# A change to a kernel

A Trainium2 kernel in raw Bass. Each change is traced through the code before it is run; then its result is given, and at the end why.

## The inputs

From the reference program:

~~~python
D_MODEL = 2048
BATCH = 1
SEQ = 256
DEPTH = 1
PLE_DIM = 256
MIX_WIDTH = D_MODEL
HG_KEY = 128
HG_VAL = 128
HG_WIDTH = MIX_WIDTH // 2
HG_HEADS = HG_WIDTH // HG_KEY
ATT_HEAD_DIM = 128
ATT_WIDTH = MIX_WIDTH - HG_WIDTH
ATT_HEADS = ATT_WIDTH // ATT_HEAD_DIM
DILATED_BRANCHES = ((128, 1), (512, 4), (2048, 16))
ATT_BLOCK = 128
CHUNK = 64
D_FF = 5632
CONV_WIDTH = 3
EPS = 1e-6
IN_SIZES = (HG_WIDTH, HG_WIDTH, HG_WIDTH, HG_WIDTH, ATT_WIDTH, ATT_WIDTH, ATT_WIDTH)
IN_COLS = sum(IN_SIZES)
MEM_LEN = 256
HEAD_DIM = 128
N_CONV_GROUPS = 4
CONV_W = N_CONV_GROUPS * HEAD_DIM
CONV_K = 31
N_FOX_HEADS = 8
FOX_W = N_FOX_HEADS * HEAD_DIM
N_MEM_HEADS = 4
MEM_W = N_MEM_HEADS * HEAD_DIM
MIX_W = CONV_W + FOX_W + MEM_W
Q_BLOCK = 128
FORGET_BIAS_INIT = 2.0
D_IN = 3 * CONV_W + 4 * FOX_W + N_FOX_HEADS + 2 * MEM_W
_drawn_inputs = setup_inputs
def setup_inputs(seed=0):
    out = dict(first_inputs(seed))
    for name, value in second_inputs(seed + 1).items():
        if name != "x":
            out[name + "_2"] = value
    return out
def setup_inputs(seed=0):
    import zlib
    import numpy as np
    out = dict(_drawn_inputs(seed))
    spreads = {}
    factors = {'conv_b': 3.489,
     'mem_2': 3.391,
     'norm_g_2': 4.972,
     'mem_norm_g_2': 8.0,
     'b_f_2': 64.0,
     'conv_b_2': 39.043,
     'conv_ln_g_2': 42.152,
     'conv_ln_b_2': 171.871,
     'w_mem_kv_2': 3.228}
    for name, (base, spread) in spreads.items():
        noise = np.random.default_rng([zlib.crc32(name.encode()), seed]).standard_normal(out[name].shape)
        drawn = base * np.exp(spread * noise) if base else spread * noise
        out[name] = __import__('jax').numpy.asarray(drawn.astype(out[name].dtype))
    for name, factor in factors.items():
        out[name] = (out[name] * factor).astype(out[name].dtype)
    return out
~~~

## The kernel

This version passes the check below. Parts that the changes do not touch are left out, as marked.

~~~python
from contextlib import ExitStack
import numpy as np
import concourse.bass as bass
from concourse import mybir
F32 = mybir.dt.float32
F32R = mybir.dt.float32r
BF16 = mybir.dt.bfloat16
U8 = mybir.dt.uint8
ALU = mybir.AluOpType
ACT = mybir.ActivationFunctionType
AX_X = mybir.AxisListType.X
P = 128
T = 256
D = 2048
KT = D // P
# ... lines 16 to 20 left out
FT = FF // P
DOWN_CELLS = 11
BW = KT * P
NS = 4
# ... lines 25 to 28 left out
FOX_ROWS = 2 * PARTS * HEADS
QUARTERS = 4
# ... lines 31 to 35 left out
G_UP, U_UP = 80, 80
G_DOWN, U_DOWN = 168, 168
G_PE = 232
# ... lines 39 to 58 left out
class Chain:
    def __init__(self, eng, sem):
        self.eng, self.sem, self.base, self.j = eng, sem, 0, 0
    def link(self, ins):
        self.j += 1
        ins.then_inc(self.sem, 1)
        self.eng.wait_ge(self.sem, self.base + self.j)
# ... lines 66 to 71 left out
def build(nc, a, out):
    with ExitStack() as ctx:
        def sem(name):
            return ctx.enter_context(nc.semaphore(name))
# ... lines 76 to 93 left out
        ident = sb("ident", [P, P])
        ones = sb("ones", [P, P])
# ... lines 96 to 99 left out
        rstd = sb("rstd", [P, T])
        acc = sb("acc", [P, T])
        cols = sb("cols", [P, 32])
        dummy = sb("dummy", [P, 2])
        eps = sb("eps", [P, 1])
        conv_at = at[0]
        lmask = sb("lmask", [P, LEVELS, 2 * P], U8)
        mult = sb("mult", [P, 3 * P], BF16)
# ... lines 108 to 116 left out
        KB = 1024
# ... lines 118 to 168 left out
        xs_p = act_a[:, 8:10, :]
# ... lines 170 to 199 left out
        fs = work2("fs", [P, 4 * P])
# ... lines 201 to 212 left out
        sq4 = work2("sq4", [P, 2, T])
        sq3 = sq4[:, 0, :]
        y_parts = (slice(0, 4), slice(4, 8), slice(8, 10), slice(10, 12), slice(12, 14), slice(14, 16))
        out_parts = (slice(0, 2), slice(2, 4), slice(4, 8), slice(8, 12), slice(12, 14), slice(14, 16))
        h4 = over("h4", a_at, 0, [P, KT, T])
        o_out = over("o_out", a_at, 16 * KB, [P, KT, T])
        assert at[0] <= nc.sbuf_top, at[0] - nc.sbuf_top
        ps = ctx.enter_context(nc.psum_tensor("ps", [P, 2, 2 * T], F32))
        ps_lev = ctx.enter_context(nc.psum_tensor("ps_lev", [P, 2, 2, T], F32))
        ps_sc = ctx.enter_context(nc.psum_tensor("ps_sc", [P, 2 * T], F32))
        ps_t = ctx.enter_context(nc.psum_tensor("ps_t", [P, 2 * T], F32))
        bank_a = ctx.enter_context(nc.psum_tensor("bank_a", [P, 2 * T], F32))
        ps_a, ps_cross = bank_a[:, 0:T], bank_a[:, T:T + P]
        bank_b = ctx.enter_context(nc.psum_tensor("bank_b", [P, 2 * T], F32))
        ps_b = bank_b[:, 0:T]
# ... lines 228 to 231 left out
        whole_outputs = [ps_lev[:, 0, 0, :], ps_lev[:, 1, 0, :], ps_sc[:, 0:T], ps_t[:, 0:T]]
        pair_banks = [*wide_banks, ps_sc[:, :], ps_t[:, :], bank_b[:, :], ps[:, 0, :], ps[:, 1, :]]
        S = {}
        def s(name):
            if name not in S:
                S[name] = sem(name)
            return S[name]
        once = {name: (kind, n + 1) for kind, names in (
            ("summed", ("x_summed", "mixed_summed", "h1_summed", "mem_summed", "y_summed", "h3_summed", "uc_summed",
                        "usq_summed", "h4_summed")),
            ("mean_square", ("uc_ms",)),
# ... lines 243 to 249 stand in the diff
            return s(kind), n
        steps = {name: (kind, n * count) for kind, count, names in (
            ("square_added", KT, ("mixed_acc", "y_acc", "h3_acc", "h4_acc")),
            ("gain_put", KT, ("mixed_gain", "y_gain", "h4_gain")),
            ("residual_made", QUARTERS, ("h1_made", "h2_made")),
            ("tile_high", KT, ("xs_mem_hi", "xs_u_hi")),
            ("quarter_squared", QUARTERS, ("x_squared", "h1_sq")),
        ) for n, name in enumerate(names)}
        def step(name, n):
            kind, before = steps[name]
            return s(kind), n + before
# ... lines 261 to 263 left out
        vector_step, scalar_step, pool_step = sem("vector_step"), sem("scalar_step"), sem("pool_step")
# ... lines 265 to 267 left out
        def output_made(eng, g, o, last, before):
            eng.wait_ge(*((w_used, g + 1) if o == last else (part_made, before + o + 1)))
# ... lines 270 to 296 left out
        def _(sp):
# ... lines 298 to 312 left out
            for c in range(QUARTERS):
                part = cells_of(c)
                for g in range(2):
                    sp.dma_start(stage[:, g, part], a["w_a"][g][:, part]).then_inc(first_landed(g, c)[0], 16)
# ... lines 317 to 319 left out
            for dst, name in ((ident, "ident"), (ones, "ones"), (mult, "mult"), (bias_att, "bias_att"),
# ... lines 321 to 330 left out
            for c in range(2 * QUARTERS):
                load(G_OUT + NS + c, a["w_a"][G_OUT + NS + c], (G_OUT + NS + c) % NS)
                if c >= QUARTERS:
                    part = x_part(c - QUARTERS)
                    sp.dma_start(x_in[:, part], a["xT"][:, part]).then_inc(s("x_back"), 16)
# ... lines 336 to 342 left out
            load_run(G_DOWN + 4, G_PE - G_DOWN - 4, a["w_down"][4:])
            for j in range(G_AHEAD - G_PE):
                load(G_PE + j, a["w_b"][j], (G_PE + j) % NS)
            sp.wait_ge(w_hi, G_PG + 1)
            sp.dma_start(ahead[:, :], a["w_b"][G_AHEAD - G_PE]).then_inc(w_landed[G_AHEAD % NS], 16)
            load_run(G_AHEAD + 1, G_CONV + 3 - G_AHEAD, a["w_b"][G_AHEAD + 1 - G_PE:])
# ... lines 349 to 352 left out
            load_run(G_CONV + 4, N_BLOCKS - G_CONV - 4, a["w_b"][G_CONV + 4 - G_PE:])
            for n, part in enumerate(out_parts):
                sp.wait_ge(s("o_ready"), n + 1)
                sp.dma_start(out[:, part, :], o_out[:, part, :]).then_inc(s("out_done"), 16)
            sp.wait_ge(s("out_done"), len(out_parts) * 16)
        @block.scalar
        def _(act):
            chain = Chain(act, scalar_step)
            link = chain.link
            def ahead_hi():
                act.wait_ge(w_landed[G_AHEAD % NS], 16 * (G_AHEAD // NS + 1))
                act.wait_ge(w_used, G_AHEAD - NS + 1)
                act.activation(whi[:, G_AHEAD % NS, :], ahead[:, :], ACT.Copy).then_inc(w_hi, 1)
            def hi(start, i, per, j, cells=KT):
                slot = (start + j) % NS
                act.wait_ge(w_landed[slot], i * (16 * per // NS) + 16 * ((start + j) // NS + 1))
                act.activation(whi[:, slot, 0:cells * P], stage[:, slot, 0:cells * P], ACT.Copy).then_inc(w_hi, 1)
            def evac(u, b, ahead=0, bank=None):
                act.wait_ge(w_used, u + ahead + 1)
                act.wait_ge(out_free, u + 1)
                act.activation(small[:, b, :], (ps[:, b, :] if bank is None else bank)[:, T:2 * T], ACT.Copy).then_inc(small_ready, 1)
            def inverse_root(t, waits, done):
                act.wait_ge(*waits)
                link(act.activation(t, t, ACT.Ln))
                act.activation(t, t, ACT.Exp, scale=-0.5).then_inc(done, 1)
            def ln_ahead():
                act.preload_act_table(ACT.Ln)
            def norm(t, name, sums):
                act.wait_ge(*event(name + "_summed"))
                link(act.activation(t, sums, ACT.Ln, scale=1.0 / D, bias=eps[:, 0:1]))
                act.activation(t, t, ACT.Exp, scale=-0.5).then_inc(event(name + "_norm")[0], 1)
            def split_hi(dst, src, done, scale=1.0):
                act.activation(dst, src, ACT.Copy, scale=scale).then_inc(step(done, 0)[0] if done in steps else s(done), 1)
# ... lines 386 to 388 left out
            act.activation(dummy[:, 1:2], dummy[:, 0:1], ACT.Copy).then_inc(small_ready, FIRST)
            ln_ahead()
            for c in range(QUARTERS):
# ... lines 392 to 394 left out
                act.activation(squares[:, quarter(c), :], h[:, quarter(c), :], ACT.Square).then_inc(step("x_squared", 0)[0], 1)
                act.wait_ge(s("xg"), (c + 1) * KT // QUARTERS)
                act.activation(act_a[:, quarter(c), 0:T], xg[:, quarter(c), :], ACT.Copy).then_inc(s("xs_x_hi"), 1)
            act.wait_ge(w_landed[3], 16)
            act.activation(whi[:, 3, :], stage[:, 3, :], ACT.Copy).then_inc(w_hi, FIRST + 1)
# ... lines 400 to 404 left out
            def attention_turned(n):
                wait(act, "p_turned", n + 1)
                act.activation(pT[:, :], ps_t[:, 0:3 * P], ACT.Copy).then_inc(s("pT_ready"), 1)
            def attention_out(n):
                wait(act, "att_out", n + 1)
                act.activation(xs_mix[:, bass.ds(HEADS + n, 1), 0:T], ps_b.unsqueeze(1), ACT.Copy).then_inc(s("att_hi"), 1)
            def recurrence_out(n):
                wait(act, "o_done", 2 * n + 2)
                act.activation(xs_mix[:, bass.ds(n, 1), 0:T], osb[:, :].unsqueeze(1), ACT.Copy).then_inc(s("o_hi"), 1)
            def tanh(e, x, lin, done, i, scale=1.0):
                wait(act, lin, i + 1)
                act.activation(e[:, :], x[:, :], ACT.Tanh, scale=scale).then_inc(s(done), 1)
            def turned(dst, ready, done, i):
                wait(act, ready, i + 1)
                act.activation(dst[:, :, :], ps_t[:, 0:T].rearrange("p (a b) -> p a b", a=2), ACT.Copy).then_inc(s(done), 1)
            def attention_exp(i):
                wait(act, "att_max", i + 1)
                act.activation(sm[:, 0:P], sm[:, 0:P], ACT.Exp, bias=cols[:, 2:3]).then_inc(s("att_exp"), 1)
                act.activation(sm[:, P:3 * P], sm[:, P:3 * P], ACT.Exp, bias=cols[:, 3:4]).then_inc(s("att_exp"), 1)
            def cross(i):
                wait(act, "lev_ready", i * 5 + 5)
                act.activation(sT[:, P:2 * P], ps_cross, ACT.Copy).then_inc(s("cross_ready"), 1)
            def recurrence_squared(i):
                wait(act, "hg_out", i + 1)
                act.activation(osq[:, :], ps_a, ACT.Square).then_inc(s("osq_ready"), 1)
# ... lines 430 to 479 left out
            def mixers_head(i, before, memory=True, behind=0):
# ... lines 481 to 483 left out
                tanh(ef, hfx, "hf_lin", "hf_tanh", i, scale=0.5)
# ... lines 485 to 526 left out
            ln_ahead()
# ... lines 528 to 532 left out
            ln_ahead()
            for j in range(4):
                act.wait_ge(w_used, U_OUT + j + 1)
                act.wait_ge(out_free, U_OUT + j + 1)
                act.activation(small[:, j % 2, :], out_banks[j][:, T:2 * T], ACT.Copy).then_inc(small_ready, 1)
# ... lines 538 to 543 left out
            norm(rstd[:, :], "mixed", ps_a)
            def split_h1(c):
                act.wait_ge(*step("h1_made", c + 1))
                for k in range(KT)[quarter(c)]:
                    split_hi(act_a[:, k, 0:T], h[:, k, :], "xs_u_hi", column("ln_ffn_pre", k))
            def square_h1(c):
                act.activation(mixed[:, quarter(c), :], h[:, quarter(c), :], ACT.Square).then_inc(step("h1_sq", 0)[0], 1)
# ... lines 551 to 555 left out
            ln_ahead()
            def first_tap(block, b):
                w = [vec[:, bass.ds(V["conv"] + 4 * block + c, 1)] for c in (2, 3)]
                act.wait_ge(s("up_ready"), block + 1)
                act.activation(cy[:, b, :], upb[:, b, 2:T + 2], ACT.Identity, scale=w[0], bias=w[1])\
                   .then_inc(s("tap_made"), 1)
            def split_gated(pair):
                act.wait_ge(s("gv_done"), pair + 1)
                act.activation(big[:, bass.ds(pair, 1), 0:T], cy[:, 1:2, :], ACT.Copy).then_inc(s("xs_g_hi"), 1)
            def mlp_pairs(i, first=False, last=False):
                for q in range(2):
                    u = U_UP + 4 * i + 2 * q
                    pair = 2 * i + q
                    if first and not q:
                        hi(G_UP, 0, 4, 3)
                        for n, bank in enumerate(wide_banks):
                            act.wait_ge(w_used, u + n + 1)
                            act.wait_ge(out_free, u + n + 1)
                            act.activation(small[:, n, :], bank[:, T:2 * T], ACT.Copy).then_inc(small_ready, 1)
                        evac(u + 2, 0)
                        hi(G_UP, 0, 4, 4)
                        norm(rstd[:, :], "h1", ps_b)
# ... lines 578 to 585 left out
                    else:
                        if not (isinstance(i, int) and i == 1 and not q):
                            evac(u, 0)
                        hi(G_UP, i, 4, 2 * q + 3, DOWN_CELLS if last and q else KT)
# ... lines 590 to 592 left out
                        hi(G_UP, i, 4, 2 * q + 4, DOWN_CELLS if last else KT)
# ... lines 594 to 600 left out
            with act.Fori(0, FT // 2 - 3) as n:
                mlp_pairs(n + 2)
            mlp_pairs(FT // 2 - 1, last=True)
            split_gated(FT - 1)
            def down_pair(i, first=False, last=False):
                for j in range(8):
                    if first and j == 2:
                        norm(acc[:, :], "mem", ps_sc[:, 0:T])
                    if j % 4 == 3:
# ... lines 610 to 617 stand in the diff
                    hi(G_DOWN, i, 8, j + 3, KT if last and j + 3 >= 8 else DOWN_CELLS)
            down_pair(0, first=True)
            with act.Fori(0, KT // 2 - 2) as n:
                down_pair(n + 1)
            act.wait_ge(s("p_in"), 16)
            for k in range(2):
                split_hi(xs_p[:, k, 0:T], p_raw[:, k, :], "xs_p_hi")
            down_pair(KT // 2 - 1, last=True)
            def keep(pairs):
                for p in pairs:
                    o = 2 * p + 1
                    output_made(act, G_PE + o // 8, o % 8, 7, o // 8 * 7)
                    act.activation(pe_out[:, 2 * p:2 * p + 2, :], pair_banks[p % len(pair_banks)].rearrange("p (a b) -> p a b", a=2),
                                   ACT.Copy).then_inc(s("pe_kept"), 1)
            def split_h2(n):
                act.wait_ge(*step("h2_made", n + 1))
                act.activation(xs_h[:, y_parts[n], 0:T], h[:, y_parts[n], :], ACT.Copy).then_inc(s("xs_h_hi"), 1)
            norm(rstd[:, :], "y", ps_a)
            hi(G_PE, 0, 0, 3)
# ... lines 637 to 640 left out
            hi(G_PE, 0, 0, 4)
# ... lines 642 to 645 left out
            act.activation(dummy[:, 0:1], rstd[:, 0:1], ACT.Sigmoid)
            def split_h3(k):
                act.wait_ge(s("h3_ready"), k + 1)
                act.activation(act_a[:, bass.ds(k, 1), 0:T], h[:, bass.ds(k, 1), :], ACT.Copy,
                               scale=column("norm_g_2", k)).then_inc(s("xs_n_hi"), 1)
# ... lines 651 to 666 left out
            ln_ahead()
            for n in range(GROUPS):
# ... lines 669 to 672 left out
                if n == 0:
                    norm(rstd[:, :], "h3", ps_b)
                else:
                    hi(G_CONV, 0, 0, 2 * n + 4)
                if n == GROUPS - 1:
                    act.wait_ge(*event("z_abs"))
                    act.activation(z1[:, :], z1[:, :], ACT.Exp, scale=-1.0).then_inc(event("z_exp")[0], 1)
                    act.wait_ge(*event("z_exp"))
                    act.activation(z1[:, :], z1[:, :], ACT.Ln, bias=1.0).then_inc(event("z_ln")[0], 1)
                act.wait_ge(s("cv_lin"), n + 1)
                act.activation(ce[:, :], cx[:, 1, :], ACT.Tanh, scale=0.5).then_inc(s("cv_sig"), 1)
                if n == 0:
                    hi(G_CONV, 0, 0, 4)
                    act.wait_ge(s("fox_in"), 3 * 16)
                    act.activation(wfg_hi, wfg[:, :, :], ACT.Copy).then_inc(event("wfg_split")[0], 1)
            def fox_turned(n):
                wait(act, "fp_turned", n + 1)
                act.activation(fpT[:, 0:3 * P], ps_t[:, 0:3 * P], ACT.Copy).then_inc(s("fpT_ready"), 1)
            def fox_out(n):
                wait(act, "fo_done", n + 1)
                act.activation(xs_y[:, bass.ds(GROUPS + n, 1), 0:T], fo[:, :].unsqueeze(1), ACT.Copy).then_inc(s("fo_hi"), 1)
            def tap_column(tap, k):
                return vec[:, bass.ds(V["taps"] + k * TAPS + tap, 1)]
            def first_taps():
                act.wait_ge(s("u_ready"), GROUPS)
                for k in range(GROUPS):
                    act.activation(uc[:, k, :], upad[:, k, 0:T], ACT.Identity, scale=tap_column(0, k),
                                   bias=column("conv_b_2", k)).then_inc(s("product_made"), 1)
            def tap_products(i, j):
# ... lines 702 to 704 left out
                for k in range(GROUPS):
                    act.activation(made[:, k:k + 1, :], upad[:, k:k + 1, bass.ds(4 * i + j, T)], ACT.Copy,
                                   scale=tap_column(4 * i + j, k)).then_inc(s("product_made"), 1)
            def fox_head(i, before=None):
# ... lines 709 to 733 left out
                act.activation(fge[:, :], fgx[:, :], ACT.Tanh, scale=0.5).then_inc(s("fg_tanh"), 1)
                wait(act, "fv_turned", i + 1)
                act.activation(fvtok[:, :, :], ps_b.rearrange("p (a b) -> p a b", a=2), ACT.Copy).then_inc(s("fvtok_ready"), 1)
                wait(act, "fox_max", i + 1)
                act.activation(fs[:, 0:P], fs[:, 0:P], ACT.Exp, bias=cols[:, 10:11], accum_out=cols[:, 12:13]).then_inc(s("fox_exp"), 1)
                act.activation(fs[:, P:3 * P], fs[:, P:3 * P], ACT.Exp, bias=cols[:, 11:12], accum_out=cols[:, 13:14]).then_inc(s("fox_exp"), 1)
# ... lines 740 to 744 left out
            def memory_turned(n):
                act.wait_ge(s("mp_turned"), n + 1)
                act.activation(fpT[:, :], ps_t[:, :], ACT.Copy).then_inc(s("mpT_ready"), 1)
            def memory_out(n):
                act.wait_ge(s("mo_done"), n + 1)
                act.activation(xs_y[:, GROUPS + HEADS + n, 0:T], fo[:, :], ACT.Copy).then_inc(s("mo_hi"), 1)
            for n in range(MEM_HEADS):
# ... lines 752 to 761 left out
                for t in range(2):
                    act.activation(fs[:, t * T:t * T + T], ps_sc[:, t * T:t * T + T], ACT.Exp, bias=cols[:, 20 + t:21 + t],
                                   accum_out=cols[:, 22 + t:23 + t]).then_inc(s("mem_exp"), 1)
                act.wait_ge(s("mg_lin"), n + 1)
                act.activation(fge[:, :], fgx[:, :], ACT.Tanh, scale=0.5).then_inc(s("mg_tanh"), 1)
                act.wait_ge(s("mv_turned"), n + 1)
                act.activation(fvtok[:, :, :], ps_b.rearrange("p (a b) -> p a b", a=2), ACT.Copy).then_inc(s("mvtok_ready"), 1)
            act.wait_ge(s("cl_ready"), GROUPS)
            act.activation(usq[:, :, :], uc[:, :, :], ACT.Tanh, scale=0.5).then_inc(event("cl_sig")[0], 1)
            for k in range(GROUPS):
# ... lines 772 to 774 left out
                    memory_turned(MEM_HEADS - 1)
                if k == 0:
                    act.wait_ge(*event("cs_ready"))
                    act.activation(xs_cv[:, :, 0:T], uc[:, :, :], ACT.Copy).then_inc(s("xs_cv_hi"), 1)
                if k == 2:
                    memory_out(MEM_HEADS - 1)
                act.wait_ge(s("cg_lin"), k + 1)
                act.activation(usq[:, k, :], sg_c[:, k, :], ACT.Tanh, scale=0.5).then_inc(s("cg_sig"), 1)
            for k in range(GROUPS):
# ... lines 784 to 790 stand in the diff
                    hi(G_OUT2, i, 4, j + 3)
            for j in range(3):
                evac(U_OUT2 + 12 + j, j % 2, G_OUT2 - U_OUT2)
                if j < 1:
# ... lines 795 to 801 stand in the diff
            link = chain.link
            def lo(start, i, per, j, cells=KT):
                dve.wait_ge(w_hi, i * per + (start + j + 1))
                slot = (start + j) % NS
                part = slice(0, cells * P)
                dve.tensor_tensor(wlo[:, slot, part], stage[:, slot, part], whi[:, slot, part].bitcast(F32),
                                  ALU.subtract).then_inc(w_lo, 1)
            def ahead_lo():
                dve.wait_ge(w_hi, G_AHEAD + 1)
# ... lines 811 to 816 left out
            def scaled(u, b, dst, done, by=None, factor=None):
                dve.wait_ge(out_free, u + 3)
                by = rstd[:, :] if by is None else by
                if factor is None:
                    dve.tensor_tensor(dst, tmp[:, b, :], by, ALU.mult).then_inc(s(done), 1)
                else:
                    dve.scalar_tensor_tensor(out=dst, in0=tmp[:, b, :], scalar=factor, in1=by,
                                             op0=ALU.mult, op1=ALU.mult).then_inc(s(done), 1)
            def queries_scaled(u, b):
                dve.wait_ge(out_free, u + 3)
                for half, dst in ((slice(0, P), aqT[:, 0:P]), (slice(P, T), aqT[:, T - 1:P - 1:-1])):
                    dve.scalar_tensor_tensor(out=dst, in0=tmp[:, b, half], scalar=SCALE, in1=rstd[:, half],
# ... lines 829 to 832 left out
            link(dve.memset(eps[:, :], EPS))
            dve.memset(dummy[:, :], 0.0).then_inc(out_free, FIRST)
            dve.memset(warm[:, :], 0.0).then_inc(out_free, 2)
            def quarters_added(t, ready):
                for c in range(1, QUARTERS):
                    dve.wait_ge(*step(ready, c + 1))
                    link(dve.tensor_tensor(t[:, quarter(0), :], t[:, quarter(0), :], t[:, quarter(c), :], ALU.add))
            def quarter_halved(t, done):
                link(dve.tensor_tensor(t[:, 0:2, :], t[:, 0:2, :], t[:, 2:4, :], ALU.add))
                dve.tensor_tensor(acc[:, :], t[:, 0, :], t[:, 1, :], ALU.add).then_inc(event(done)[0], 1)
# ... lines 843 to 860 left out
            middle, half, ex = cols[:, 16:24], cols[:, 24:32], cols[:, 8:16]
# ... lines 862 to 871 left out
            def mem_lo(tiles):
                for k in tiles:
                    dve.wait_ge(*step("xs_mem_hi", k + 1))
# ... lines 875 to 877 left out
            def recurrence_gain(n):
                wait(dve, "osq_ready", n + 1)
                dve.scalar_tensor_tensor(out=on1[:, :], in0=ps_a, scalar=column("hgrn_norm", n), in1=eg[:, :],
                                         op0=ALU.mult, op1=ALU.mult).then_inc(s("gained"), 1)
            def recurrence_variance(n):
                wait(dve, "o_summed", n + 1)
                dve.tensor_scalar(var[:, :], ps_a, 1.0 / P, EPS, ALU.mult, ALU.add).then_inc(s("var_ready"), 1)
# ... lines 885 to 887 left out
            def attention_split(n):
                wait(dve, "att_hi", n + 1)
                dve.tensor_tensor(xs_mix[:, bass.ds(HEADS + n, 1), T:2 * T], ps_b.unsqueeze(1),
# ... lines 891 to 896 left out
            def recurrence_split(n):
                wait(dve, "o_hi", n + 1)
                dve.tensor_tensor(xs_mix[:, bass.ds(n, 1), T:2 * T], osb[:, :].unsqueeze(1),
# ... lines 900 to 915 left out
            def decay_made(i, levels=5):
# ... lines 917 to 919 left out
                link(dve.tensor_scalar(pfx[:, :], ef[:, :], cols[:, bass.ds(24 + i, 1)], cols[:, bass.ds(16 + i, 1)],
# ... lines 921 to 926 left out
            def attention_max(i):
# ... lines 928 to 930 left out
                link(dve.tensor_reduce(cols[:, 0:1], sm[:, 0:P], AX_X, ALU.max))
                link(dve.tensor_reduce(cols[:, 1:2], sm[:, P:3 * P], AX_X, ALU.max))
                dve.tensor_scalar(cols[:, 2:4], cols[:, 0:2], -1.0, None, ALU.mult).then_inc(s("att_max"), 1)
            def attention_weights(i):
                wait(dve, "att_exp", 2 * i + 2)
                link(dve.tensor_tensor(sm[:, :], sm[:, :], mult[:, :], ALU.mult))
                link(dve.tensor_reduce(cols[:, 4:5], sm[:, 0:P], AX_X, ALU.add))
                link(dve.tensor_reduce(cols[:, 5:6], sm[:, P:3 * P], AX_X, ALU.add))
                link(dve.reciprocal(cols[:, 6:8], cols[:, 4:6]))
                dve.tensor_scalar(sm[:, 0:P], sm[:, 0:P], cols[:, 6:7], None, ALU.mult).then_inc(s("p_ready"), 1)
                dve.tensor_scalar(sm[:, P:3 * P], sm[:, P:3 * P], cols[:, 7:8], None, ALU.mult).then_inc(s("p_ready"), 1)
# ... lines 942 to 945 left out
            def first_head():
                u = U_MIX
                dve.tensor_tensor(hfx[:, :], first_outputs[0], rstd[:, :], ALU.mult).then_inc(s("hf_lin"), 1)
                dve.scalar_tensor_tensor(out=hqx[:, :], in0=first_outputs[1], scalar=0.5, in1=rstd[:, :],
                                         op0=ALU.mult, op1=ALU.mult).then_inc(s("hq_lin"), 1)
                dve.tensor_tensor(iT[:, :], first_outputs[2], rstd[:, :], ALU.mult).then_inc(s("i_ready"), 1)
# ... lines 952 to 1083 left out
            dve.wait_ge(*step("mixed_gain", KT))
# ... lines 1085 to 1088 left out
            def residual(t, c, name):
                dve.tensor_tensor(h[:, quarter(c), :], h[:, quarter(c), :], t[:, quarter(c), :], ALU.add).then_inc(step(name, 0)[0], 1)
            def split_h1(c):
                for k in range(KT)[quarter(c)]:
                    dve.wait_ge(*step("xs_u_hi", k + 1))
# ... lines 1094 to 1172 left out
            for k in range(2):
                dve.wait_ge(s("xs_p_hi"), k + 1)
                dve.tensor_tensor(xs_p[:, k, T:2 * T], p_raw[:, k, :], xs_p[:, k, 0:T].bitcast(F32),
                                  ALU.subtract).then_inc(s("xs_p"), 1)
            down_pair(KT // 2 - 1, last=True)
            def y_scaled(n):
                part = y_parts[n]
                by = rstd[:, :].unsqueeze(1).to_broadcast([P, part.stop - part.start, T])
                link(dve.tensor_tensor(y[:, part, :], y[:, part, :], by, ALU.mult))
            def y_added(n):
                part = y_parts[n]
                dve.tensor_tensor(h[:, part, :], h[:, part, :], y[:, part, :], ALU.add).then_inc(step("h2_made", 0)[0], 1)
            def split_h2(n):
                part = y_parts[n]
                dve.wait_ge(s("xs_h_hi"), n + 1)
                dve.tensor_tensor(xs_h[:, part, T:2 * T], h[:, part, :],
                                  xs_h[:, part, 0:T].bitcast(F32), ALU.subtract).then_inc(s("xs_h"), 1)
            lo(G_PE, 0, 0, 1)
            lo(G_PE, 0, 0, 2)
            dve.wait_ge(*step("y_gain", KT))
# ... lines 1193 to 1234 left out
            def logits_added():
# ... lines 1236 to 1238 left out
                dve.tensor_tensor(fs[rows, 0:T], ps_t[rows, 0:T], fs[rows, T:2 * T], ALU.add).then_inc(s("fl_added"), 1)
# ... lines 1240 to 1246 left out
            for n in range(GROUPS):
# ... lines 1248 to 1264 left out
                if n == 1:
                    dve.wait_ge(*event("wfg_split"))
# ... lines 1267 to 1274 left out
            def forget_gate():
                dve.wait_ge(*event("z_ln"))
# ... lines 1277 to 1286 left out
            def fox_gated(n):
                wait(dve, "fo_ready", n + 1)
                dve.scalar_tensor_tensor(out=fo[:, :], in0=ps_a, scalar=0.5, in1=fge[:, :],
                                         op0=ALU.mult, op1=ALU.mult).then_inc(s("fo_done"), 1)
            def fox_split(n):
                wait(dve, "fo_hi", n + 1)
                dve.tensor_tensor(xs_y[:, bass.ds(GROUPS + n, 1), T:2 * T], fo[:, :].unsqueeze(1),
                                  xs_y[:, bass.ds(GROUPS + n, 1), 0:T].bitcast(F32), ALU.subtract).then_inc(s("fo_split"), 1)
            def fox_head(i, before=None):
# ... lines 1296 to 1300 left out
                for n, t in enumerate((cpos, cneg)):
# ... lines 1302 to 1315 left out
                link(dve.tensor_tensor(fs[:, 0:3 * P], ps_sc[:, 0:3 * P], bias_fox, ALU.add))
                link(dve.tensor_reduce(cols[:, 8:9], fs[:, 0:P], AX_X, ALU.max))
                link(dve.tensor_reduce(cols[:, 9:10], fs[:, P:3 * P], AX_X, ALU.max))
                dve.tensor_scalar(cols[:, 10:12], cols[:, 8:10], -1.0, None, ALU.mult).then_inc(s("fox_max"), 1)
                lo(G_FOX, i, 4, 6)
                wait(dve, "fox_exp", 2 * i + 2)
                link(dve.reciprocal(cols[:, 14:16], cols[:, 12:14]))
                dve.tensor_scalar(fs[:, 0:P], fs[:, 0:P], cols[:, 14:15], None, ALU.mult).then_inc(s("fp_ready"), 1)
                dve.tensor_scalar(fs[:, P:3 * P], fs[:, P:3 * P], cols[:, 15:16], None, ALU.mult).then_inc(s("fp_ready"), 1)
# ... lines 1325 to 1335 left out
            by_mean = mu[:, :].unsqueeze(1).to_broadcast([P, GROUPS, T])
            def memory_gated(n):
                dve.wait_ge(s("mo_ready"), n + 1)
                dve.scalar_tensor_tensor(out=fo[:, :], in0=ps_a, scalar=0.5, in1=fge[:, :],
# ... lines 1340 to 1344 left out
            for n in range(MEM_HEADS):
# ... lines 1346 to 1355 left out
                link(dve.tensor_reduce(cols[:, 18:20], ps_sc[:, :].rearrange("p (c t) -> p c t", c=2), AX_X, ALU.max))
                dve.tensor_scalar(cols[:, 20:22], cols[:, 18:20], -1.0, None, ALU.mult).then_inc(s("mem_max"), 1)
# ... lines 1358 to 1361 left out
                link(dve.reciprocal(cols[:, 24:26], cols[:, 22:24]))
                for t in range(2):
                    dve.tensor_scalar(fs[:, t * T:t * T + T], fs[:, t * T:t * T + T], cols[:, 24 + t:25 + t], None,
# ... lines 1365 to 1376 left out
            dve.wait_ge(*event("cl_sig"))
# ... lines 1378 to 1404 left out
            def out2(i, j, ahead):
                u = U_OUT2 + 4 * i + j
                add(u, j % 2)
                if ahead:
                    lo(G_OUT2, i, 4, j + 3)
                dve.wait_ge(out_free, u + 3)
                k = 4 * i + j
                dve.tensor_tensor(h4[:, bass.ds(k, 1), :], tmp[:, j % 2:j % 2 + 1, :], h[:, bass.ds(k, 1), :],
                                  ALU.add).then_inc(s("h4_ready"), 1)
            with dve.Fori(0, 3) as i:
                for j in range(4):
# ... lines 1416 to 1427 stand in the diff
        def _(pool):
            chain = Chain(pool, pool_step)
            link = chain.link
            def decays(i):
                wait(pool, "fk_ready", i + 1)
                wait(pool, "q_ready", i + 1)
                wait(pool, "lev_ready", i * 5)
                for L in range(LEVELS):
                    m = 2 ** L
# ... lines 1437 to 1444 left out
                    if L == 0:
                        both = ones[:, :].unsqueeze(1).to_broadcast([P, 2, P])
# ... lines 1447 to 1457 left out
            def squares_and_gain(count, tile, sq, ready, done, gain):
                link(pool.memset(acc[:, :], 0.0))
                total = acc[:, :].unsqueeze(1)
                with pool.Fori(0, count) as i:
# ... lines 1462 to 1464 left out
                    pool.tensor_tensor(total, total, sq, ALU.add).then_inc(step(done + "_acc", 0)[0], 1)
                    if gain is not None:
                        g = column(gain, i).unsqueeze(2).to_broadcast([P, 1, T])
                        pool.tensor_tensor(tile(i), tile(i), g, ALU.mult).then_inc(step(done + "_gain", 0)[0], 1)
                    pool.wait_ge(*step(done + "_acc", i + 1))
                    chain.leave(count)
            squares_and_gain(KT, lambda i: mixed[:, bass.ds(i, 1), :], sq1[:, :].unsqueeze(1),
                             lambda i: pool.wait_ge(out_free, U_OUT + i + 3), "mixed", "ln_mix_post")
            pool.wait_ge(*event("h1_norm"))
            def token_norm(i, first=False):
                for q in range(4):
# ... lines 1476 to 1478 left out
                    src = first_up[:, q, :] if first and q < 2 else tmp[:, q % 2, :]
                    pool.tensor_tensor(upb[:, q % 2, 2:T + 2], src, rstd[:, :], ALU.mult).then_inc(s("up_ready"), 1)
            def memory_square(k):
                tile = mem_again[:, bass.ds(k, 1), :]
                link(pool.tensor_tensor(sq1[:, :].unsqueeze(1), tile, tile, ALU.mult))
                link(pool.tensor_tensor(acc[:, :], acc[:, :], sq1[:, :], ALU.add))
            token_norm(0, first=True)
            pool.wait_ge(s("mem_back"), 16)
            link(pool.memset(acc[:, :], 0.0))
# ... lines 1488 to 1497 left out
            for k in range(HEADS):
                pool.tensor_tensor(mkv[:, k, :], mkv[:, k, :], acc[:, :], ALU.mult).then_inc(s("mkv_ready"), 1)
            pool.wait_ge(s("mkv_ready"), HEADS)
            squares_and_gain(KT - 1, lambda i: y[:, bass.ds(i, 1), :], sq2[:, :].unsqueeze(1),
                             lambda i: pool.wait_ge(out_free, U_DOWN + i + 3), "y", "ln_ffn_post")
            pool.wait_ge(*step("y_acc", KT))
            pool.tensor_tensor(y[:, KT - 1, :], y[:, KT - 1, :], column("ln_ffn_post", KT - 1).to_broadcast([P, T]),
                               ALU.mult).then_inc(step("y_gain", 0)[0], 1)
            pool.wait_ge(*event("y_norm"))
            squares_and_gain(KT, lambda i: h[:, bass.ds(i, 1), :], sq3.unsqueeze(1),
# ... lines 1508 to 1528 left out
            squares_and_gain(KT - 1, lambda i: h4[:, bass.ds(i, 1), :], sq4[:, 0:1, :],
                             lambda i: pool.wait_ge(s("h4_ready"), i + 1), "h4", "final_g")
        @block.tensor
        def _(pe):
# ... lines 1533 to 1537 left out
            def cells(slot, bank, xs, order, opens=True, closes=True, ready=None):
                for n, c in enumerate(order):
                    if ready is not None:
                        ready(c)
                    ins = product(slot, c, xs[:, c, :], bank, opens and n == 0, closes and n == len(order) - 1)
                return ins
# ... lines 1544 to 1549 left out
            def column_sums(dst, srcs, waits, done):
                for n, src in enumerate(srcs):
                    pe.wait_ge(*waits(n))
                    ins = pe.matmul(dst, ones[:, :], src, start=n == 0, stop=n == len(srcs) - 1)
                ins.then_inc(event(done)[0], 1)
            def turn(dst, src, done, inc=1):
                ins = pe.transpose(dst, src, ident[:, :])
                if inc:
                    ins.then_inc(s(done), 1)
            def masked_scores(q, k, terms):
                for t, (c0, c1) in enumerate(((0, P), (P, 3 * P))):
                    rows, n = slice(t * P, t * P + P), c1 - c0
                    for m, (l, r) in enumerate(terms(rows, n)):
                        pe.matmul(ps_sc[:, c0:c1], l, r, start=m == 0, stop=False)
                    ins = pe.matmul(ps_sc[:, c0:c1], q[:, rows], k[:, 0:n], start=not terms(rows, n), stop=True)
# ... lines 1565 to 1568 left out
            def recurrence_summed(n):
                wait(pe, "gained", n + 1)
                pe.matmul(ps_a, ones[:, :], osq[:, :], start=True, stop=True).then_inc(s("o_summed"), 1)
# ... lines 1572 to 1579 left out
            def levels(i, which):
                for n in which:
# ... lines 1582 to 1585 left out
                    if n == 0:
                        for c in range(2):
                            tile = slice(c * P, c * P + P)
                            ins = pe.matmul(ps_lev[:, 0, 0, tile], kk[:, tile], qq[:, tile], start=True, stop=True)
                    else:
                        dst = ps_lev[:, n // 2 % 2, n % 2, 0:P] if n < LEVELS else ps_cross
                        ins = pe.matmul(dst, lev_in[:, n - 1, 0:P], lev_in[:, n - 1, P:T], start=True, stop=True)
                    if n % 2 or n == LEVELS:
                        ins.then_inc(s("lev_ready"), 1)
# ... lines 1595 to 1613 left out
            def recurrence_weighted(i):
                wait(pe, "lev_used", (i + 1) * LEVELS)
                wait(pe, "cross_ready", i + 1)
                weighted(ps_a, vtok, sT).then_inc(s("hg_out"), 1)
# ... lines 1618 to 1622 left out
            def first_head():
# ... lines 1624 to 1627 left out
                for c in range(QUARTERS):
                    for g, dst in enumerate(first_outputs[:2]):
                        pe.wait_ge(*first_landed(g, c))
                        for k in range(KT)[quarter(c)]:
                            if g == 0:
                                pe.wait_ge(s("xg"), k + 1)
                            ins = pe.matmul(dst, stage[:, g, k * P:(k + 1) * P], xg[:, k, :], start=k == 0, stop=k == KT - 1)
                        if c == QUARTERS - 1:
                            ins.then_inc(w_used, 1)
                pe.wait_ge(w_landed[2], 16)
                for k in range(KT):
                    ins = pe.matmul(first_outputs[2], stage[:, 2, k * P:(k + 1) * P], xg[:, k, :], start=k == 0, stop=k == KT - 1)
                ins.then_inc(w_used, 1)
# ... lines 1641 to 1731 left out
            column_sums(ps_a, [acc[:, :]], lambda n: step("mixed_acc", KT), "mixed_summed")
# ... lines 1733 to 1735 left out
            for part in (slice(0, KT // 2), quarter(2), quarter(3)):
                for j, bank in enumerate(wide_banks):
                    if part.start == 0:
                        pe.wait_ge(w_lo, G_UP + j + 1)
                    ins = cells((G_UP + j) % NS, bank, act_a, range(KT)[part], opens=part.start == 0, closes=part.stop == KT,
                                ready=None if j else lambda c: pe.wait_ge(s("xs_u"), c + 1))
                    if part.stop == KT:
                        ins.then_inc(w_used, 1)
# ... lines 1744 to 1749 left out
            column_sums(ps_b, [acc[:, :]], lambda n: event("h1_halved"), "h1_summed")
# ... lines 1751 to 1754 left out
            column_sums(ps_sc[:, 0:T], [acc[:, :]], lambda n: event("mem_sum"), "mem_summed")
            with pe.Fori(0, KT // 2) as i:
                for j in range(8):
                    part, bank = j % 4, j // 4
                    pe.wait_ge(w_lo, G_DOWN + 8 * i + j + 1)
                    if part == 0:
                        pe.wait_ge(out_free, U_DOWN + 2 * i + bank + 1)
                    if j < 4:
                        pe.wait_ge(s("xs_g"), DOWN_CELLS * (part + 1))
                    for c in range(DOWN_CELLS):
                        k = DOWN_CELLS * part + c
                        ins = product((G_DOWN + j) % NS, c, big[:, k, :], bank, k == 0, k == FT - 1)
                    ins.then_inc(w_used, 1)
# ... lines 1768 to 1770 left out
            def parts(g, outs, last, per, xs, pairs_from=None):
                pe.wait_ge(w_lo, g + 1)
                for o in outs:
                    if pairs_from is None:
                        place = whole_outputs[o]
                    else:
                        pair = (pairs_from + o) // 2
                        if pair >= len(pair_banks):
                            pe.wait_ge(s("pe_kept"), pair - len(pair_banks) + 1)
                        if pair >= len(pair_banks) - 2:
                            pe.wait_ge(out_free, U_PG + 2)
                        place = pair_place(pairs_from + o)
                    for c in range(per):
                        cell = slice((o * per + c) * P, (o * per + c + 1) * P)
                        x_hi, x_lo = xs[:, c, 0:T], xs[:, c, T:2 * T]
                        pe.matmul(place, whi[:, g % NS, cell], x_hi, start=c == 0, stop=False)
                        pe.matmul(place, whi[:, g % NS, cell], x_lo, start=False, stop=False)
# ... lines 1788 to 1796 stand in the diff
                for _ in range(n):
                    pe.matmul(ps_sc[:, 0:P], ones[:, :], ident[:, :], start=True, stop=True)
            for part in (slice(0, KT // 2), *y_parts[2:]):
                opens = part.start == 0
                if part.stop == KT:
                    cells((G_PG + 2) % NS, gate_banks[2], xs_h, range(KT // 2, KT // 2 + 2), opens=False, closes=False)
                for j in range(3 if opens else 2):
                    if opens:
                        pe.wait_ge(s("pe_kept"), (2, len(pair_banks) - 1, len(pair_banks))[j])
                        pe.wait_ge(w_lo, G_PG + j + 1)
# ... lines 1807 to 1813 stand in the diff
                        keep_clock(3)
                    if part.stop == KT:
                        ins.then_inc(w_used, 1)
            cells((G_PG + 2) % NS, gate_banks[2], xs_h, range(KT // 2 + 2, KT), opens=False).then_inc(w_used, 1)
            pe.wait_ge(w_lo, G_PG + 4)
            pe.wait_ge(out_free, U_PG + 3)
            cells((G_PG + 3) % NS, gate_banks[3], xs_h, range(KT)).then_inc(w_used, 1)
            with pe.Fori(0, 3) as i:
                for j in range(4):
# ... lines 1823 to 1831 left out
            column_sums(ps_b, [acc[:, :]], lambda n: step("h3_acc", KT), "h3_summed")
            for j in range(2, 2 * GROUPS):
                whole(G_CONV, 0, 0, j, U_CONV + j, j % 2, act_a)
                if j == 2 * GROUPS - 3:
                    pe.wait_ge(*event("wfg_ready"))
                    for k in range(KT):
                        ins = pe.matmul(ps_t[0:2 * FOX_ROWS, :], wfg_parts[:, k, :], act_a[:, k, :], start=k == 0, stop=k == KT - 1)
                    ins.then_inc(s("fl_parts"), 1)
                if j == 2 * GROUPS - 2:
                    pe.wait_ge(s("fl_added"), 1)
                    pe.matmul(ps_t[0:FOX_ROWS, 0:T], both_rows[:, :], fs[0:2 * FOX_ROWS, 0:T], start=True, stop=True).then_inc(s("fl_ready"), 1)
            def fox_turned(n):
                wait(pe, "fp_ready", 2 * n + 2)
                for c in range(3):
                    turn(ps_t[:, c * P:(c + 1) * P], fs[:, c * P:(c + 1) * P], "fp_turned", c == 2)
            def fox_out(n):
                wait(pe, "fvtok_ready", n + 1)
                wait(pe, "fpT_ready", n + 1)
                weighted(ps_a, fvtok, fpT).then_inc(s("fo_ready"), 1)
# ... lines 1851 to 1872 left out
            def memory_turned(n):
                pe.wait_ge(s("mp_ready"), 2 * n + 2)
                for t in range(2):
                    for m in range(2):
                        turn(ps_t[:, m * T + t * P:m * T + t * P + P], fs[:, t * T + m * P:t * T + m * P + P],
                             "mp_turned", t and m)
            def memory_out(n):
# ... lines 1880 to 1882 left out
                pe.matmul(ps_a, fvtok[:, 0, :], fpT[:, 0:T], start=True, stop=False)
                pe.matmul(ps_a, fvtok[:, 1, :], fpT[:, T:2 * T], start=False, stop=True).then_inc(s("mo_ready"), 1)
            pe.wait_ge(s("mkv_ready"), HEADS)
            for n in range(MEM_HEADS):
# ... lines 1887 to 1898 left out
                for t in range(2):
                    ins = pe.matmul(ps_sc[:, t * T:t * T + T], fqT[:, t * P:t * P + P], mkv[:, n, :], start=True, stop=True)
                ins.then_inc(s("msc_ready"), 1)
                turn(ps_b[:, 0:P], mkv[:, MEM_HEADS + n, 0:P], None, 0)
                turn(ps_b[:, P:T], mkv[:, MEM_HEADS + n, P:T], "mv_turned")
                if n == 0:
                    column_sums(ps_lev[:, 0, 0, :], [sg_c[:, 2, :]], lambda n: event("uc_sum"), "uc_summed")
                if n == 2:
                    column_sums(ps_lev[:, 1, 0, :], [usq[:, 0, :]], lambda n: event("usq_sum"), "usq_summed")
# ... lines 1908 to 1914 left out
            parts(G_PW, range(GROUPS), GROUPS - 1, GROUPS, xs_cv)
# ... lines 1916 to 1923 left out
                whole(G_OUT2, 3, 4, j, U_OUT2 + 12 + j, j % 2, xs_y, order)
            await_block(G_OUT2, 3, 4, 3, U_OUT2 + 15)
            slot = (G_OUT2 + 3) % NS
            last_out = ps[:, 1, 0:T]
            pe.matmul(last_out, ident[:, :], h[:, KT - 1, :], start=True, stop=False)
            for c in order:
                cell = slice(c * P, (c + 1) * P)
                pe.matmul(last_out, whi[:, slot, cell], xs_y[:, c, 0:T], start=False, stop=False)
# ... lines 1932 to 1939 stand in the diff
    f32, b16 = np.float32, mybir.dt.np(BF16)
    get = {n: np.asarray(x) for n, x in inputs.items()}
    def features(x):
        return np.ascontiguousarray(x.T.reshape(-1, P, x.shape[0]).transpose(1, 0, 2))
    def vector(x):
        return x.reshape(-1, P).T
    def blocks(w):
        k, n = w.shape
        return w.reshape(k // P, P, n // P, P).transpose(2, 1, 0, 3).reshape(n // P, P, k)
# ... lines 1949 to 1972 left out
    for part in range(PARTS):
        fox_rows[:, part, :, 2 * HEADS + 2 + part] = 1
# ... lines 1975 to 1995 left out
    arrays = {
# ... lines 1997 to 2000 left out
        "ident": np.eye(P, dtype=f32), "ones": np.ones((P, P), f32), "mult": tiles(count[:, turned]).astype(b16),
# ... lines 2002 to 2013 left out
    return np.ascontiguousarray(got.transpose(1, 0, 2).reshape(D, T).T).reshape(1, T, D)
~~~

## The check

Each version is built for the chip and then run in the instruction-level simulator with its race detector on. The run must end, and the outputs must be finite and agree with the reference within bounds. A version can fail by a data race, a semaphore race, a deadlock, NaN or inf, wrong values, a read of memory that it has not written, or a refusal by the build. The simulator fills memory that was never written with NaN and refuses most reads of bytes that still belong to an earlier tile.

## Change 1, to the kernel above

~~~diff
--- before.py
+++ after.py
@@ -243,7 +243,7 @@
             ("normed", ("x_norm", "mixed_norm", "h1_norm", "mem_norm", "y_norm", "h3_norm", "uc_norm", "h4_norm")),
             ("squares_added", ("mem_sum", "uc_sum", "usq_sum")),
             ("vector_made", ("x_halved", "h1_halved", "wfg_ready", "z_abs", "usq_ready", "cs_ready")),
-            ("scalar_made", ("wfg_split", "z_exp", "z_ln", "cl_sig", "h4_last_sq")),
+            ("scalar_made", ("wfg_split", "z_exp", "z_ln", "cl_sig", "h4_last_sq", "h4_root", "h4_copied")),
         ) for n, name in enumerate(names)}
         def event(name):
             kind, n = once[name]
@@ -610,8 +610,9 @@
                         act.wait_ge(w_used, G_DOWN + 8 * i + j + 1)
                         act.wait_ge(out_free, U_DOWN + 2 * i + j // 4 + 1)
                         act.activation(small[:, j // 4, :], ps[:, j // 4, T:2 * T], ACT.Copy).then_inc(small_ready, 1)
+                    if last and j == 6:
+                        ln_ahead()
                     if last and j == 7:
-                        ln_ahead()
                         act.wait_ge(out_free, U_DOWN + KT + 2)
                         act.wait_ge(*step("y_acc", KT - 1))
                         act.activation(y_sq[:, :], y[:, KT - 1, :], ACT.Square).then_inc(step("y_acc", 0)[0], 1)
@@ -784,7 +785,7 @@
                 act.wait_ge(s("yc_ready"), k + 1)
                 split_hi(xs_y[:, k, 0:T], usq[:, k, :], "xs_yc_hi")
             hi(G_PW, 0, 0, 3)
-            ln_ahead()
+            act.preload_act_table(ACT.Sqrt)
             with act.Fori(0, 3) as i:
                 for j in range(4):
                     evac(U_OUT2 + 4 * i + j, j % 2, G_OUT2 - U_OUT2)
@@ -795,7 +796,10 @@
                     hi(G_OUT2, 0, 0, 12 + j + 3)
             act.wait_ge(w_used, N_BLOCKS)
             act.activation(sq4[:, 1, :], ps[:, 1, 0:T], ACT.Square).then_inc(event("h4_last_sq")[0], 1)
-            norm(rstd[:, :], "h4", ps_a)
+            act.wait_ge(*event("h4_summed"))
+            act.activation(cols[:, 4:6], ps_a[:, 0:2], ACT.Sqrt, scale=1.0 / D, bias=eps[:, 0:1]).then_inc(event("h4_root")[0], 1)
+            act.wait_ge(*event("h4_norm"))
+            act.activation(rstd[:, :], bank_b[:, 0:T], ACT.Copy).then_inc(event("h4_copied")[0], 1)
         @block.vector
         def _(dve):
             chain = Chain(dve, vector_step)
@@ -1416,12 +1420,18 @@
                     out2(i, j, True)
             for j in range(3):
                 out2(3, j, j < 1)
+            dve.wait_ge(*event("h4_root"))
+            link(dve.reciprocal(cols[:, 6:8], cols[:, 4:6]))
+            for t in range(2):
+                dve.tensor_scalar(fs[:, t * P:(t + 1) * P], ident[:, :], cols[:, 6 + t:7 + t], None, ALU.mult).then_inc(s("h4_diagonal"), 1)
+            dve.wait_ge(*step("h4_gain", KT - 1))
             dve.wait_ge(*event("h4_norm"))
-            dve.wait_ge(*step("h4_gain", KT - 1))
+            by_rows = bank_b[:, 0:T]
             for part in out_parts[:-1]:
-                by = rstd[:, :].unsqueeze(1).to_broadcast([P, part.stop - part.start, T])
+                by = by_rows.unsqueeze(1).to_broadcast([P, part.stop - part.start, T])
                 dve.tensor_tensor(o_out[:, part, :], h4[:, part, :], by, ALU.mult).then_inc(s("o_ready"), 1)
-            link(dve.tensor_tensor(o_out[:, KT - 2, :], h4[:, KT - 2, :], rstd[:, :], ALU.mult))
+            link(dve.tensor_tensor(o_out[:, KT - 2, :], h4[:, KT - 2, :], by_rows, ALU.mult))
+            dve.wait_ge(*event("h4_copied"))
             dve.scalar_tensor_tensor(out=o_out[:, KT - 1, :], in0=ps[:, 1, 0:T], scalar=column("final_g", KT - 1),
                                      in1=rstd[:, :], op0=ALU.mult, op1=ALU.mult).then_inc(s("o_ready"), 1)
         @block.gpsimd
@@ -1788,9 +1798,9 @@
                         ins = pe.matmul(place, wlo[:, g % NS, cell], x_hi, start=False, stop=c == per - 1)
                     ins.then_inc(w_used if o == last else part_made, 1)
             pe.wait_ge(s("xs_p"), 2)
-            parts(G_PE, range(4), 7, 2, xs_p, 0)
+            parts(G_PE, range(2), 7, 2, xs_p, 0)
             column_sums(ps_a, [acc[:, :], y_sq[:, :]], lambda n: step("y_acc", KT - 1 + n), "y_summed")
-            parts(G_PE, range(4, 8), 7, 2, xs_p, 0)
+            parts(G_PE, range(2, 8), 7, 2, xs_p, 0)
             parts(G_PE + 1, range(8), 7, 2, xs_p, 8)
             def keep_clock(n):
                 pe.wait_ge(s("pe_kept"), 3)
@@ -1807,7 +1817,7 @@
                     for c in range(KT)[part]:
                         if not j:
                             if c == KT // 4:
-                                keep_clock(3)
+                                keep_clock(1)
                             pe.wait_ge(s("xs_h"), c // 4 + 1 if c < KT // 2 else c // 2 - 1)
                         ins = product((G_PG + j) % NS, c, xs_h[:, c, :], gate_banks[j], opens and c == 0, c == KT - 1)
                     if opens and not j:
@@ -1932,8 +1942,14 @@
                 pe.matmul(last_out, whi[:, slot, cell], xs_y[:, c, T:2 * T], start=False, stop=False)
                 ins = pe.matmul(last_out, wlo[:, slot, cell], xs_y[:, c, 0:T], start=False, stop=c == order[-1])
             ins.then_inc(w_used, 1)
-            column_sums(ps_a, [acc[:, :], sq4[:, 1, :]],
-                        lambda n: event("h4_last_sq") if n else step("h4_acc", KT - 1), "h4_summed")
+            pe.wait_ge(*step("h4_acc", KT - 1))
+            pe.wait_ge(*event("h4_last_sq"))
+            for t in range(2):
+                for n, src in enumerate((acc[:, :], sq4[:, 1, :])):
+                    ins = pe.matmul(ps_a[:, t:t + 1], src[:, t * P:(t + 1) * P], ones[:, 0:1], start=n == 0, stop=n == 1)
+            ins.then_inc(event("h4_summed")[0], 1)
+            pe.wait_ge(s("h4_diagonal"), 2)
+            pe.matmul(bank_b[:, 0:T], ones[:, :], fs[:, 0:T], start=True, stop=True).then_inc(event("h4_norm")[0], 1)
 def kernel(**inputs):
     import concourse.bacc as bacc
     from concourse.bass_utils import run_bass_kernel_spmd
~~~

### Trace

1. The hunks, in order.
 - Events: `"h4_root", "h4_copied"` join kind `scalar_made`, as values 6 and 7.
 - `down_pair`: `ln_ahead()` moves from trip 7 to trip 6.
 - The last Ln preload becomes `preload_act_table(ACT.Sqrt)`.
 - Scalar tail: `norm(rstd, "h4", ps_a)` becomes Sqrt of `ps_a[:, 0:2]` into `cols[:, 4:6]`, then a copy of `bank_b[:, 0:T]` into `rstd`.
 - Vector tail: reciprocal into `cols[:, 6:8]`, two scaled `ident` tiles into `fs[:, 0:256]`, new semaphore `h4_diagonal`, and output products reading `bank_b`.
 - Tensor: `parts(G_PE, ...)` splits at 2 instead of 4; `keep_clock(3)` becomes `keep_clock(1)`.
 - Tensor tail: column sums become four N=1 matmuls into `ps_a`, then a ones matmul into `bank_b` that increments `h4_norm`.

2. Does the event numbering still hold? `scalar_made` was `wfg_split` 1, `z_exp` 2, `z_ln` 3, `cl_sig` 4, `h4_last_sq` 5. The new names are appended, so old values stay. The scalar engine raises 5, then waits `h4_summed`, raises 6, waits `h4_norm`, raises 7. The matrix engine waits 5 and vector waits 6 and 7. Each later increment follows an acknowledgement of the earlier one. That closes.

3. `h4_norm` is value 8 of `normed`. Its eighth increment now comes from the tensor queue rather than the scalar queue. The earlier seven belong to phases finished before it; the matmul waits `h4_diagonal` at 2, which follows `h4_root`. No second increment can produce the 8.

4. Is the early `ln_ahead()` harmful? On trip 6 it loads the Ln set; trip 7 then runs Copy and Square. The Trainium skill's ScalarE page says cheap functions are filler in every set, and that the compiler places a load before an activation that needs one. The same applies to Copy and Square under the Sqrt set. No later Exp or Ln remains in the tail. Closed.

5. Can the `parts` split change waits? With `range(2)`, outputs 0 and 1 go to pair 0; with `range(2, 8)`, outputs 2 to 7 follow, 7 taking `w_used`. Increments of `part_made` keep their order. `column_sums` into `ps_a` now comes two outputs earlier, waiting only for `y_acc`, which the pool and the scalar Square raise independently of these outputs. No cycle appears. The definition of `wide_banks` is left out, but `ps_a` is no listed pair bank. `keep_clock(1)` issues fewer dummy matmuls into `ps_sc` under the same `pe_kept` wait of 3.

6. Arithmetic of the sums: `matmul(ps_a[:, t:t+1], src[:, tP:(t+1)P], ones[:, 0:1])` gives, on partition m, the sum over features of token tP+m. For t=0, `acc` starts and `sq4[:, 1]` adds. For t=1, `start` clears the bank's bits, not data; column 0 is already complete. Sqrt with `scale=1.0 / D, bias=eps` gives the root, reciprocal the factor, `ident` times it a diagonal, and `ones` times that diagonal puts factor n in column n on every partition. `by_rows` is right, and the value matches `exp(-0.5 ln)`.

7. Are new reads written first, and old contents finished? `cols[:, 4:6]` comes from `h4_root`; `cols[:, 6:8]` is linked before use. `fs` was last read by the memory transposes; vector's later `out2` adds follow later matrix blocks. The matmul reads both halves after `h4_diagonal` 2. `ps_b` was last visibly read for `fvtok`, acknowledged through `mvtok_ready`. Whether the `work2` arena overlaps `h4` is in left-out lines and is not guessed.

8. Operands: `tensor_tensor` takes `h4` in SBUF and `by_rows` in PSUM, one PSUM tensor. The last `scalar_tensor_tensor` takes `ps[:, 1]` in PSUM and `rstd` in SBUF, which is why the copy exists. Legal. `h4_diagonal` costs one more semaphore; the total cannot be formed from the printed lines.

9. Does anything separate the two readers of `bank_b`? Scalar: `act.wait_ge(*event("h4_norm"))`, then a copy reading `bank_b[:, 0:T]`, all 128 partitions. Vector: `dve.wait_ge(*step("h4_gain", KT - 1))`, `dve.wait_ge(*event("h4_norm"))`, then part `slice(0, 2)` reads the same 256 columns. Both are released by the same value 8. The wait on `h4_copied` stands only after the loop over five parts and the linked `KT - 2` product, so six vector reads of the bank precede it.

10. Does `h4_gain` order them? Its increments come from the pool, which waits `h4_ready` and its own accumulation; nothing there follows the scalar copy. If the gains are already done, both reads begin together right after the matmul. If they are late, timing may separate the reads, yet no semaphore does.

11. Is a read beside a read a fault? The skill's PSUM page says two engines on one bank and quadrant at once raise `PSUM_COLLISION`, ScalarE read with VectorE read included, and that colliding readers mostly get wrong data. The kernel itself respects this: `recurrence_squared` reads `ps_a` on scalar, and `recurrence_gain`, which does not use `osq`, still waits `osq_ready` before reading `ps_a`.

12. Other neighbours: the scalar Sqrt reads bank_a while the matrix engine has finished with it (`h4_summed` on the last matmul). The `bank_b` matmul starts only after the Sqrt. The vector read of `ps[:, 1]` follows the scalar Square through `h4_root`. These are ordered.

13. Weighing: values, events and queues come out right. The one unordered pair is the scalar copy and the vector products on `bank_b`, both released by `h4_norm`, same bank and all four quadrants. Byte-wise both are reads, so a checker looking only at writes would let it through; one following bank access would report it. The forecast is a PSUM bank conflict in the tail.

Verdict before the run: it fails with a data race (chance of passing: 40 in 100).

### Result

The version failed with a data race.

~~~text
PsumBankConflict: PSUM bank conflict (core 0): Activation READ(bank_b) and the earlier DVE READ(bank_b) both use PSUM bank 7, partitions 0-31, and nothing orders them: the earlier instruction is DVE instruction #1596 and engine Activation is only synchronized with DVE instructions through #1590.
Prior Instruction I-4516 : DVE TensorTensor out=[dt.float32@o_out_146_set+3584:[[4096, 128], [1, 256]]] in=[dt.float32@h4_145_set+3584:[[4096, 128], [1, 256]], dt.float32@bank_b_set:[[512, 128], [1, 256]]] op=AluOpType.mult  update:S[vector_step]++1
Current Instruction I-2347 : ACT Activation wait:S[normed]>=8 out=[dt.float32@rstd_60_set:[[256, 128], [1, 256]]] in=[dt.float32@bank_b_set:[[512, 128], [1, 256]], 0, 1, 0] func=ActivationFunctionType.Copy  update:S[scalar_made]++1
~~~

## Trying a fix

Step 9 found it: the Activation copy of `bank_b` into `rstd` needs only `normed` at 8, and so do the vector products. DVE #1596, at offset 3584 = 14 * 256, is the `KT - 2` product, the sixth bank read; synchronization stops at #1590. The `h4_copied` wait must precede all six.

~~~diff
--- before.py
+++ after.py
@@ -1427,4 +1427,5 @@
             dve.wait_ge(*step("h4_gain", KT - 1))
             dve.wait_ge(*event("h4_norm"))
+            dve.wait_ge(*event("h4_copied"))
             by_rows = bank_b[:, 0:T]
             for part in out_parts[:-1]:
@@ -1432,5 +1433,4 @@
                 dve.tensor_tensor(o_out[:, part, :], h4[:, part, :], by, ALU.mult).then_inc(s("o_ready"), 1)
             link(dve.tensor_tensor(o_out[:, KT - 2, :], h4[:, KT - 2, :], by_rows, ALU.mult))
-            dve.wait_ge(*event("h4_copied"))
             dve.scalar_tensor_tensor(out=o_out[:, KT - 1, :], in0=ps[:, 1, 0:T], scalar=column("final_g", KT - 1),
                                      in1=rstd[:, :], op0=ALU.mult, op1=ALU.mult).then_inc(s("o_ready"), 1)
~~~

The copy completes before `scalar_made` reaches 7, and only then does vector read `bank_b`, so all six pairs are ordered. The scalar copy waits for the matmul alone, which needs nothing after the vector wait, so no cycle arises. No count or space changes. The reported instructions stand near the end of the tail, which leaves little behind them; a values fault or an overlap of `fs` in left-out lines remains the small risk. Chance of passing: 90 in 100.

The patched version passed the check.

The run confirms that waiting for `h4_copied` before the first product clears the conflict; the patched version was not run on a chip. The patch cures the fault by ordering the two readers of one shared bank. The products "need only `normed` at 8" is too narrow: they also follow `dve.wait_ge(*step("h4_gain", KT - 1))`. Given up is a start of the products before the copy into `rstd`; a second bank for the copy, filled by a matmul of its own, would keep it.

## Why change 1 failed

The rule is that two engines using one PSUM bank and partition quadrant need an order between them, even when both only read. The message supplies it, and the PSUM page of the Trainium skill agrees: colliding reads raise an error and mostly return wrong data, so a chip is exposed when these reads overlap (not run). Before the change these lines were safe because the tail products took their factor from `rstd` in SBUF.

The trace in hindsight. The forecast was right, by the right cause. Steps 9 and 11 decided it, the first with the pair of readers and the second with the rule. The event values 6, 7 and 8 and the four N=1 matmuls recount correctly. The result settles step 13's doubt about the checker: it follows bank access and reports read against read. Step 10's absence of an order through `h4_gain` fits the message. Steps 5, 7 and 8 left `wide_banks`, the `work2` arena and the semaphore total to unprinted lines; the patched version keeps those choices and passes in the simulator.

To carry over. When a change moves a broadcast operand from SBUF into PSUM, list every engine that reads that bank after the producing semaphore: two engines released by one increment need an order between them, or separate banks or quadrants, even if both only read.
